# A change to a kernel

A Trainium2 kernel in Tile. Each change is traced through the code before it is run; then its result is given, and at the end why.

## The inputs

From the reference program:

~~~python
D_MODEL = 1024
BATCH = 1
SEQ = 256
DEPTH = 2
CHUNK = 64
Q_BLOCK = 128
HEAD_DIM = 64
N_HEADS_FOX = 6
N_HEADS_SB = 5
N_HEADS_DSA = 5
W_FOX = N_HEADS_FOX * HEAD_DIM
W_SB = N_HEADS_SB * HEAD_DIM
W_DSA = N_HEADS_DSA * HEAD_DIM
KV_LATENT = 128
N_IDX_HEADS = 4
IDX_DIM = 64
TOPK_MAX = 256
ROPE_THETA = 500000.0
ROPE_DIM = HEAD_DIM // 4
D_FF = 2816
N_BRANCH = 3
EPS = 1e-6
D_IN = 3 * W_FOX + N_HEADS_FOX + 3 * W_SB + W_DSA + KV_LATENT + N_IDX_HEADS * IDX_DIM + IDX_DIM + N_IDX_HEADS + N_BRANCH * D_MODEL
SWA_Q_HEADS = 8
SWA_KV_HEADS = 2
SWA_WINDOW = 128
MOBA_HEADS = 8
MOBA_BLOCK = 256
MOBA_TOPK = 3
MOBA_Q_CHUNK = 32
D_FF_2 = 4 * D_MODEL
ROPE_THETA_2 = 10000.0
NORM_EPS = 1e-6
NEG_INF = -1e30
SWA_Q_W = SWA_Q_HEADS * HEAD_DIM
SWA_KV_W = SWA_KV_HEADS * HEAD_DIM
MOBA_W = MOBA_HEADS * HEAD_DIM
IN_SPLITS = [SWA_Q_W, SWA_KV_W, SWA_KV_W, MOBA_W, MOBA_W, MOBA_W, D_MODEL, D_MODEL]
IN_W = int(sum(IN_SPLITS))
_drawn_inputs = setup_inputs
def setup_inputs(seed=0):
    out = dict(first_inputs(seed))
    for name, value in second_inputs(seed + 1).items():
        if name != "x":
            out[name + "_2"] = value
    return out
def setup_inputs(seed=0):
    import zlib
    import numpy as np
    out = dict(_drawn_inputs(seed))
    spreads = {}
    factors = {'g_kv_latent': 7.096,
     'g_idx_k': 3.031,
     'g_ffn2': 4.048,
     'g_final': 2.805,
     'rms_mix_2': 8.0,
     'q_norm_swa_2': 8.0,
     'k_norm_swa_2': 8.0,
     'q_norm_moba_2': 8.0,
     'k_norm_moba_2': 8.0,
     'swa_sinks_2': 8.0}
    for name, (base, spread) in spreads.items():
        noise = np.random.default_rng([zlib.crc32(name.encode()), seed]).standard_normal(out[name].shape)
        drawn = base * np.exp(spread * noise) if base else spread * noise
        out[name] = __import__('jax').numpy.asarray(drawn.astype(out[name].dtype))
    for name, factor in factors.items():
        out[name] = (out[name] * factor).astype(out[name].dtype)
    return out
~~~

## The kernel

This version passes the check below. Parts that the changes do not touch are left out, as marked.

~~~python
from contextlib import ExitStack
import concourse.bass as bass
import concourse.tile as tile
from concourse import mybir
from concourse._compat import with_exitstack
F32 = mybir.dt.float32
F32R = mybir.dt.float32r
BF16 = mybir.dt.bfloat16
I32 = mybir.dt.int32
AF = mybir.ActivationFunctionType
ALU = mybir.AluOpType
AX = mybir.AxisListType
PSUM = bass.MemoryType.PSUM
D = 1024
DFF = 2816
EPS = 1e-6
NEG = -1e30
BLOCKED = -3.0e38
# ... lines 19 to 26 stand in the diff
SKEW_1 = 6
JOB_GAP = 2
PREP_WAIT = 5
SEL_WAIT = 2
FIRST_GATES = 3
# ... lines 32 to 56 left out
def tile_kernel(ctx: ExitStack, tc: tile.TileContext, a, out, stages=99):
    nc = tc.nc
    V, S, T, G = nc.vector, nc.scalar, nc.tensor, nc.gpsimd
    def pool(name, bufs, **kw):
        return ctx.enter_context(tc.tile_pool(name=name, bufs=bufs, **kw))
    const = pool("const", 1)
    rawp = pool("rawp", NRAW)
    hip = pool("hip", NBUF)
    lop = pool("lop", NBUF)
    s8p = pool("s8p", NS8)
# ... lines 67 to 69 left out
    trp = pool("trp", 5, space=PSUM)
    dram = pool("dram", 1, space=bass.MemoryType.DRAM)
    ctx.enter_context(tc.manual_schedule())
    def slab8(shape, dt=F32):
        return s8p.tile(shape, dt, name="s8", tag="s8")
    spare = []
    def slab4():
        if not spare:
            both = slab8([128, 2, 4, 256])
            spare.append(both[:, 1])
            return both[:, 0]
        return spare.pop()
    def slab2(shape, dt=F32):
        return s2p.tile(shape, dt, name="s2", tag="s2")
    def bank():
        return trp.tile([128, 512], F32, name="tr")
# ... lines 86 to 88 left out
    def bc(ap, shape):
        return ap.to_broadcast(shape)
    def tk(t):
        return slice(t * 128, (t + 1) * 128)
    x = [const.tile([128, D], F32, name=f"x{t}") for t in range(2)]
    ident = const.tile([128, 128], F32, name="ident")
    cols = const.tile([128, NCOLS], F32, name="cols")
# ... lines 96 to 102 stand in the diff
    modd = [dram.tile([12, 512], F32, name=f"modd{l}") for l in range(2)]
# ... lines 104 to 110 stand in the diff
    def setup_late():
        yield 10
        S.activation(csil, cols[:, COLS["c_2"]:COLS["c_2"] + 8], AF.Silu)
        spawn(chores())
        mk = slab2([128, 3, 128])
# ... lines 116 to 118 left out
        for dst, src in ((tri, a["tri"]), (mk, a["masks"]), (rope1, a["rope1"]), (pi, a["pos"]), (inv, bc(a["inv"][None, :], [128, 32]))):
            nc.sync.dma_start(out=dst, in_=src)
            yield 2
        for l in range(2):
            for c, n, nm in ((0, 6, "b_forget"), (8, 8, "swa_sinks_2"), (32, 64, "g_idx_k")):
# ... lines 124 to 130 stand in the diff
        V.tensor_copy(pf, pi)
        w = slab2([128, 3, 2, 32])
        ang, n, nh = w[:, 0], w[:, 1], w[:, 2]
        for t in range(2):
            V.tensor_scalar(ang[:, t], inv, pf[:, t:t + 1], None, op0=ALU.mult)
        for first in (True, False):
            V.tensor_scalar(n, ang, 0.15915494309189535, MAGIC, op0=ALU.mult, op1=ALU.add)
            V.tensor_scalar(n, n, -MAGIC, None, op0=ALU.add)
            if first:
                V.tensor_scalar(nh, n, 1.0 / 4096, MAGIC, op0=ALU.mult, op1=ALU.add)
                V.tensor_scalar(nh, nh, -MAGIC, 4096.0, op0=ALU.add, op1=ALU.mult)
                V.tensor_sub(n, n, nh)
            for c in TWO_PI:
                if first:
                    V.scalar_tensor_tensor(ang, nh, -c, ang, op0=ALU.mult, op1=ALU.add)
                V.scalar_tensor_tensor(ang, n, -c, ang, op0=ALU.mult, op1=ALU.add)
            yield 2
        V.tensor_scalar(nh, ang, 1.5707963267948966, None, op0=ALU.add)
        V.tensor_scalar(n, nh, PI, -6.283185307179586, op0=ALU.is_gt, op1=ALU.mult)
# ... lines 150 to 154 left out
        spawn(launcher())
    chains = []
    jobs = []
    def spawn(gen):
        chains.append([0, gen])
# ... lines 160 to 168 left out
    def launcher():
        while True:
            kind = next((k for k in jobs if k[0]()), None)
            while kind is not None and kind[2]:
                spawn(kind[2].pop(0)())
                yield kind[1]
            if kind is not None:
                jobs.remove(kind)
            yield 1
    def transposes(src, n=128):
        pt = trp.tile([128, 4, 128], F32, name="tr")
        for i, s in enumerate(src):
            T.transpose(pt[:n, i, :], s, ident)
        return pt
    def chunks(src, k):
        return [src[:, i * 128:(i + 1) * 128] for i in range(k)]
    class HT:
        def __init__(self, sizes=None):
            self.q, self.done = {}, set()
            self.at = [(i, j) for i, n in enumerate(sizes or [4] * 8) for j in range(n)]
        def tile(self, i):
            if i not in self.q:
                self.q[i] = slab8([128, 4, 2, 256], F32R)
            return self.q[i][:, :, 0], self.q[i][:, :, 1]
        def put(self, i, t, src, n=4):
            h, l = self.tile(i)
            S.activation(h[:, :n, tk(t)], src, AF.Copy)
            yield 1
            V.tensor_sub(l[:, :n, tk(t)], src, h[:, :n, tk(t)].bitcast(F32))
            self.done |= {(i, j, t) for j in range(n)}
        def ready(self, kc, t):
            return (*self.at[kc], t) in self.done
        def get(self, kc, t, p):
# ... lines 202 to 210 stand in the diff
            self.ps = {}
            self.cols = [(n0, 0, n)] if second is None else [(n0, 0, n // 2), (second, n // 2, n // 2)]
            self.rows = [min(128, K - k) for k in range(0, K, 128)]
        def needs(self, t):
            return (t,)
        def multiply(self, t, ps, k, hi, lo):
            pr = self.rows[k]
            ps = ps[:, :self.n]
            xh, xl = self.h.get(k, t, pr)
# ... lines 220 to 237 stand in the diff
            self.kind, self.A, self.sh, self.gB = kind, A, sh, gB
            self.y = {}
            self.hT = HT()
            w = const.tile([128, 2, 8], F32, name=f"prep{len(preps)}")
# ... lines 242 to 244 left out
        def square(self, t, nh, o=0):
            S.activation(slab2([128, 512], BF16), x[t][:, nh * 512:(nh + 1) * 512], AF.Square, scale=1.0 / 32,
                         accum_out=self.ms[:, t, o + nh:o + nh + 1])
        def rsqrt(self, t):
            ms = self.ms[:, t]
            V.tensor_scalar(ms[:, 0:1], ms[:, 0:1], ms[:, 1:2], EPS, op0=ALU.add, op1=ALU.add)
            G.tensor_tensor(self.r[t], ms[:, 0:1], nhalf[:, 0:1], op=ALU.pow)
        def half(self, t, nh):
# ... lines 253 to 255 left out
            if self.kind == 1:
# ... lines 257 to 259 left out
                yield from self.put(t, nh, xs)
                return
            if self.kind == "final":
                V.tensor_tensor(xs, xs, self.gB[nh], op=ALU.mult)
                self.square(t, nh, 2)
            y = self.y[t, nh] = slab2([128, 512])
            V.tensor_tensor(y, xs, self.A[nh], op=ALU.mult)
# ... lines 267 to 291 left out
        def put(self, t, nh, src):
            pt = transposes(chunks(src, 4))
# ... lines 294 to 330 left out
        ps = bank()
# ... lines 332 to 352 left out
    held = []
# ... lines 354 to 361 left out
    def plan_ffn(l, prep, w_gu, w_down, nxt, before_down=None):
        sizes = [4, 4, 4, 4, 4, 2]
        aT = HT(sizes)
        for j in range(6):
            n, c0 = sizes[j] * 128, sum(sizes[:j]) * 128
            sg = {}
            def silu(t, ps, n=n, sg=sg):
                sg[t] = slab2([128, 512])
                S.activation(sg[t][:, :n], ps[:, :n], AF.Silu, scale=prep.r[t])
                yield
            def mul(t, ps, n=n, sg=sg, j=j):
                act = slab2([128, 512])
                V.scalar_tensor_tensor(act[:, :n], ps[:, :n], prep.r[t], sg.pop(t)[:, :n], op0=ALU.mult, op1=ALU.mult)
                yield ACT_WAIT
                pt = transposes(chunks(act, n // 128))
                yield 1
                yield from aT.put(j, t, pt[:, :n // 128], n // 128)
            def both(t, ps, silu=silu, mul=mul):
                yield from silu(t, ps[:, 0:256])
                yield from mul(t, ps[:, 256:512])
            if n == 256:
                plan.append(Block(w_gu[l], D, c0, 512, prep.hT, both, second=DFF + c0))
            else:
                plan.append(Block(w_gu[l], D, c0, n, prep.hT, silu, skew=SKEW_1 * (j == 0)))
                plan.append(Block(w_gu[l], D, DFF + c0, n, prep.hT, mul))
        if before_down:
            before_down()
        for nh in range(2):
            def add(t, ps, nh=nh):
                xs = x[t][:, nh * 512:(nh + 1) * 512]
                V.scalar_tensor_tensor(xs, ps, 0.5, xs, op0=ALU.mult, op1=ALU.add)
                yield from nxt.half(t, nh)
            if nh and nxt.kind == "final":
# ... lines 395 to 412 stand in the diff
            if sink is None:
                V.tensor_scalar(ngm[:, t:t + 1], mx[:, t:t + 1], sc, None, op0=ALU.mult)
# ... lines 415 to 423 stand in the diff
        yield 1
        if sink is not None:
            V.tensor_add(sm, sm, es)
        V.reciprocal(mx, sm)
        for t, (c0, w) in enumerate(TS):
            V.tensor_scalar(P[:, c0:c0 + w], P[:, c0:c0 + w], mx[:, t:t + 1], None, op0=ALU.mult)
        yield P_WAIT
        pt = transposes(chunks(P, 3))
        yield 1
# ... lines 433 to 456 stand in the diff
            S.activation(hi[:n, h // 2], ps[:n, 0:256], AF.Copy)
            yield 1
            V.tensor_sub(lo[:n, h // 2], ps[:n, 0:256], hi[:n, h // 2].bitcast(F32))
            self.got += len(held)
    def plan_mixer(l, prep, nxt):
        w = a["w_in"][l]
        hT, r = prep.hT, prep.r
        F = {}
        flags = set()
        def rope(v, t, heads):
            s = slab2([128, 2, 6, 16])
            z = v[:, :, 0:16]
            for cs in range(2):
                V.tensor_tensor(s[:, cs, :heads], z, bc(rope1[:, t, cs, None, :], [128, heads, 16]), op=ALU.mult)
            V.tensor_sub(v[:, :, 0:8], s[:, 0, :heads, 0:8], s[:, 1, :heads, 8:16])
            V.tensor_add(v[:, :, 8:16], s[:, 0, :heads, 8:16], s[:, 1, :heads, 0:8])
# ... lines 473 to 478 stand in the diff
            wi = F["wi"][:, t]
            iT = F["iT"]
            I = slab2([128, 512])
            S.activation(I[:, 0:448], ps[:, 0:448], AF.Copy, scale=r[t])
            S.activation(wi[:, 0:4], ps[:, 448:452], AF.Copy, scale=r[t])
            yield 1
            if t == 0:
                for u in range(2):
                    V.tensor_scalar(r8[u], r[u], 0.125, None, op0=ALU.mult)
            jk = slab2([128, 128])
            ms = wi[:, 4:6]
            V.scalar_tensor_tensor(jk, I[:, 0:128], 1.0 / 128, I[:, 0:128], op0=ALU.mult, op1=ALU.mult, accum_out=ms[:, 0:1])
            V.scalar_tensor_tensor(jk[:, :64], I[:, 384:448], 1.0 / 64, I[:, 384:448], op0=ALU.mult, op1=ALU.mult, accum_out=ms[:, 1:2])
            V.tensor_scalar(ms, ms, EPS, None, op0=ALU.add)
            G.tensor_tensor(wi[:, 6:8], ms, nhalf[:, 0:2], op=ALU.pow)
            yield 2
            V.scalar_tensor_tensor(I[:, 384:448], I[:, 384:448], wi[:, 7:8], rowb[:, l, 32:96], op0=ALU.mult, op1=ALU.mult)
            rope(I[:, 128:448].rearrange("p (h d) -> p h d", d=64), t, 5)
            V.tensor_copy(I[:, 448:512], I[:, 384:448])
            yield 2
            pt = transposes(chunks(I, 4))
# ... lines 500 to 506 stand in the diff
        def index_scores():
# ... lines 508 to 531 stand in the diff
            for _ in range(8):
                for t, (c0, wd) in enumerate(TS):
                    m8 = small.tile([128, 8], F32, name="m8")
                    V.max(out=m8, in_=acc[:, c0:c0 + wd])
                    V.match_replace(out=acc[:, c0:c0 + wd], in_to_replace=m8, in_values=acc[:, c0:c0 + wd], imm_value=TAKEN)
                    yield 1
            F["sel"] = slab2([128, 384], BF16)
            V.tensor_scalar(F["sel"], acc, -3.2e38, NEG, op0=ALU.is_gt, op1=ALU.mult)
            yield SEL_WAIT
            flags.add("sel")
        yc = Pairs(5)
        def qc(t, ps):
            Q = slab2([128, 512])
            S.activation(Q[:, 0:320], ps[:, 0:320], AF.Copy, scale=r[t])
            while ("idx", t) not in flags:
                yield 1
# ... lines 548 to 553 stand in the diff
            rk = F["wi"][:, t, 6:7]
            S.activation(Q[:, 320:384], kv[:, 0:64], AF.Copy, scale=rk)
            S.activation(F["vc"][:, t], kv[:, 64:128], AF.Copy, scale=rk)
            yield 1
            rope(Q[:, 0:384].rearrange("p (h d) -> p h d", d=64), t, 6)
            V.tensor_copy(Q[:, 384:448], Q[:, 320:384])
            V.tensor_copy(Q[:, 448:512], Q[:, 320:384])
# ... lines 561 to 588 stand in the diff
            def f(t, ps):
                F[name, t] = slab2([128, 512])
                S.activation(F[name, t][:, :n], ps[:, :n], AF.Copy, scale=r[t])
# ... lines 592 to 620 stand in the diff
            yield from vf(t, ps)
            if t == 0:
                return
            yield 1
            f = small.tile([128, 2, 6], F32, name="f")
            fa = small.tile([128, 2, 6], F32, name="fa")
            for u in range(2):
                V.tensor_add(f[:, u], F["va", u][:, 384:390], rowb[:, l, 0:6])
            yield 2
            S.activation(fa, f, AF.Abs)
            S.activation(fa, fa, AF.Exp, scale=-1.0)
            S.activation(fa, fa, AF.Ln, bias=1.0)
# ... lines 633 to 635 left out
            V.tensor_scalar(f, f, 8.0, None, op0=ALU.mult)
            yield 5
            ps = bank()
            T.matmul(ps[:, 0:6], tri[:, 0:128], f[:, 0], start=True, stop=True)
            T.matmul(ps[:, 8:14], tri[:, 128:256], f[:, 0], start=True, stop=False)
            T.matmul(ps[:, 8:14], tri[:, 0:128], f[:, 1], start=False, stop=True)
# ... lines 642 to 644 left out
            flags.add("c8")
        def qa(t, ps):
            if t == 0:
                F["qe"], F["qo"] = slab4(), slab4()
                G.memset(F["qe"][64:128, 0:3], 0.0)
                G.memset(F["qo"][0:64, 0:3], 0.0)
                G.memset(F["qe"][64:65, 0:3], 1.0)
                G.memset(F["qo"][0:1, 0:3], 1.0)
            z = slab2([128, 384])
            S.activation(z, ps[:, :384], AF.Copy, scale=r[t])
            yield 3
            pt = transposes(chunks(z, 3))
            yield 1
            S.activation(F["qe"][0:64, 0:3, tk(t)], pt[0:64, 0:3], AF.Copy)
            V.tensor_copy(F["qo"][64:128, 0:3, tk(t)], pt[64:128, 0:3])
            flags.add(("qa", t))
        def ka(t, ps):
            if t == 0:
                F["ke"], F["ko"] = slab4(), slab4()
            ze, zo = slab2([128, 3, 128]), slab2([128, 3, 128])
            G.memset(ze[:, :, 64:128], 0.0)
            G.memset(zo[:, :, 0:64], 0.0)
            kv = ps[:, :384].rearrange("p (h e d) -> p h e d", e=2, d=64)
            S.activation(ze[:, :, 0:64], kv[:, :, 0], AF.Copy, scale=r[t])
            S.activation(zo[:, :, 64:128], kv[:, :, 1], AF.Copy, scale=r[t])
            while "c8" not in flags:
# ... lines 671 to 675 left out
            for z, nm in ((ze, "ke"), (zo, "ko")):
                pt = transposes([z[:, i] for i in range(3)])
                yield 1
                S.activation(F[nm][:, 0:3, tk(t)], pt[:, 0:3], AF.Copy)
            flags.add(("ka", t))
# ... lines 681 to 688 stand in the diff
        plan.append(Block(w, D, 1798, 320, hT, value("vb", 320)))
        plan.append(Block(w, D, 2118, 320, hT, qc))
        plan.append(Block(w, D, 768, 390, hT, va))
        plan.append(Block(w, D, 1158, 320, hT, sb_side("qb", r8)))
        plan.append(Block(w, D, 1478, 320, hT, sb_side("kb", r)))
        plan.append(Block(w, D, 0, 384, hT, qa))
# ... lines 695 to 703 stand in the diff
        def gate(i, nh):
            def f(t, ps):
                gates[i, nh, t] = slab2([128, 512])
                S.activation(gates[i, nh, t], ps, AF.Copy, scale=r[t])
                yield
            plan.append(Block(w, D, 2890 + i * D + nh * 512, 512, hT, f))
        for nh in range(2):
# ... lines 711 to 713 left out
            plan_merge(nh, ((yc, a["w_up_dsa"][l], 320, 2), (yb, a["w_up_sb"][l], 320, 1), (ya, a["w_up_fox"][l], 384, 0)), gates, mT)
        for nh in range(2):
            def add(t, ps, nh=nh):
                xs = x[t][:, nh * 512:(nh + 1) * 512]
                V.tensor_add(xs, ps, xs)
                yield from nxt.half(t, nh)
            plan.append(Block(a["w_out"][l], D, nh * 512, 512, mT, add))
        plan.append(busy.clear)
    def plan_merge(nh, branches, gates, mT):
# ... lines 723 to 729 left out
        plan.append(lambda: spawn(sigmoids()))
        for j, (y, wu, K, i) in enumerate(branches):
            def f(t, ps, i=i, j=j):
                g = gates.pop((i, nh, t))
# ... lines 734 to 738 left out
                if j == len(branches) - 1:
                    yield MERGE_WAIT
                    pt = transposes(chunks(mg.pop(t), 4))
# ... lines 742 to 760 left out
    def plan_mix2(l, prep, nxt, F, before_out):
        w = a["w_in_2"][l]
        hT = prep.hT
        flags = set()
# ... lines 765 to 780 left out
        def q_side(name, i):
            def f(t, ps):
                if t == 0:
                    F[name] = slab4()
                    F[name, "r"] = const.tile([128, 2, 2, 8], F32, name=f"{name}r{l}")
                rr = F[name, "r"][:, t]
                z = slab2([128, 512])
                S.activation(z, ps, AF.Copy)
                yield from moments(z, 8, rr[:, 0])
# ... lines 790 to 792 left out
                V.tensor_scalar(rr[:, 1], rr[:, 0], -0.125, None, op0=ALU.mult)
                V.tensor_scalar(rr[:, 0], rr[:, 0], 0.125, None, op0=ALU.mult)
                pt = transposes(chunks(y.rearrange("p h a b -> p (h a b)"), 4))
                yield 1
                S.activation(F[name][:, :, tk(t)], pt, AF.Copy)
                flags.add((name, t))
            return f
        def normed(src, heads, t, i, y):
# ... lines 801 to 803 left out
            S.activation(z, src, AF.Copy)
            yield from moments(z, heads, rr[:, :heads])
            yield 2
            V.tensor_tensor(xn[:, :heads], xn[:, :heads], bc(rr[:, :heads, None], [128, heads, 64]), op=ALU.mult)
# ... lines 808 to 814 stand in the diff
            yield from normed(ps[:, 0:128], 2, t, 1, y[:, 0:2])
            V.tensor_copy(y[:, 4:6], bc(y[:, 0:1], [128, 2, 2, 32]))
            V.tensor_copy(y[:, 6:8], bc(y[:, 1:2], [128, 2, 2, 32]))
# ... lines 818 to 834 stand in the diff
            S.activation(F["vb", t], ps, AF.Copy)
            flags.add(("vb", t))
            yield
# ... lines 838 to 859 stand in the diff
                gates[i, nh, t] = slab2([128, 512])
                S.activation(gates[i, nh, t], ps, AF.Copy)
                yield
            plan.append(Block(w, D, 2304 + i * D + nh * 512, 512, hT, f))
        plan.append(Block(w, D, 0, 512, hT, q_side("qa", 0), skew=SKEW_2))
        plan.append(jobs2)
        plan.append(Block(w, D, 512, 256, hT, ka))
        plan.append(Block(w, D, 1792, 512, hT, vb))
        plan.append(Block(w, D, 768, 512, hT, q_side("qb", 2)))
        plan.append(Block(w, D, 1280, 512, hT, kb))
# ... lines 870 to 873 left out
        for nh in range(2):
            plan_merge(nh, ((ya, a["w_o_swa_2"][l], 512, 0), (yb, a["w_o_moba_2"][l], 512, 1)), gates, mT)
        plan.append(lambda: mod_row(gt, l, 2))
        plan.append(before_out)
        plan_res(a["w_out_2"][l], D, mT, gt, nxt)
        plan.append(busy.clear)
    def plan_res(w, K, hT, gt, nxt, cuts=(0, 512, 1024)):
        for c, e in zip(cuts, cuts[1:]):
            def add(t, ps, c=c, e=e):
                xs = x[t][:, c:e]
                tmp = slab2([128, 512])[:, :e - c]
                V.tensor_tensor(tmp, ps[:, :e - c], gt[c // 512][:, c % 512:c % 512 + e - c], op=ALU.mult)
                V.tensor_add(xs, xs, tmp)
                if nxt == "out":
                    nc.sync.dma_start(out=out[0, tk(t), c:e], in_=xs)
                elif nxt:
                    yield from nxt(t, c // 512)
# ... lines 891 to 893 left out
            plan.append(Block(w, K, c, e - c, hT, add))
    def plan_mlp2(l, prep, gt, nxt, before_down=None, cuts=(0, 512, 1024)):
        for part in range(2):
            uT = HT()
            for j in range(4):
                def up(t, ps, j=j, uT=uT):
                    u = slab2([128, 512])
                    S.activation(u, ps, AF.Relu)
                    S.activation(u, u, AF.Square)
                    yield UP_WAIT
# ... lines 904 to 927 stand in the diff
    F2 = [{}, {}]
    p_ffn = [Prep(1, gcol("g_ffn1", 0))]
    p = p_ffn[0]
    for l in range(2):
# ... lines 932 to 947 left out
        plan_ffn(l, p, a["w_ffn2_gu"], a["w_ffn2_down"], q, (lambda q=q: (plan_tables(0, F2[0]), plan.append(lambda: (mod_row(q.A, 0, 1), mod_row(q.sh, 0, 0))))) if l else None)
        plan.append("stage")
        p = q
    for l in range(2):
        gt = []
        q = Prep(2, [], [])
        plan_mix2(l, p, (lambda t, nh, q=q: q.half(t, nh)), F2[l], lambda l=l, q=q, gt=gt: (mod_row(q.A, l, 4), mod_row(q.sh, l, 3), mod_row(gt, l, 5)))
# ... lines 955 to 993 left out
        raw = rawp.tile([128, 4, 512], F32, name="raw")
# ... lines 995 to 1007 left out
    def emit_split(pi, lo_part):
# ... lines 1009 to 1012 left out
        hi, lo = parts[pi]
# ... lines 1014 to 1048 left out
        for _ in half1:
# ... lines 1050 to 1068 left out
        for _ in half0:
# ... lines 1070 to 1074 left out
    for ui, (pi, t) in enumerate(units):
# ... lines 1076 to 1090 left out
        hi, lo = parts[pi]
# ... lines 1092 to 1096 left out
        if t == 1:
            parts.pop(pi)
            freed += 1
        split_step(min(pi + LEAD, freed + NBUF - 1, len(pieces) - 1))
    for _ in range(60):
        step()
    if stages < 99:
        for t in range(2):
            nc.sync.dma_start(out=out[0, tk(t), :], in_=x[t])
# ... lines 1106 to 1108 left out
def host_arrays(inputs):
# ... lines 1110 to 1113 left out
    for l in range(2):
        for k in ("g_ffn1", "g_mix", "g_ffn2", "g_kv_latent"):
            v = np.asarray(inputs[k])[l].reshape(-1, 128).T
# ... lines 1117 to 1120 left out
    arr["pos"] = np.ascontiguousarray(np.asarray(inputs["positions_2"]).reshape(2, 128).T)
    i = np.arange(128)
    arr["ident"] = np.eye(128, dtype=f32)
    le = (i[:, None] <= i[None, :]).astype(f32)
    arr["tri"] = np.concatenate([le, np.ones((128, 128), f32), -(i[:, None] >= i[None, :]).astype(f32),
# ... lines 1126 to 1133 stand in the diff
    cs = np.stack([np.cos(ang), np.sin(ang)], axis=1).astype(f32)
    cs = np.concatenate([cs, cs], axis=-1)
    arr["rope1"] = np.ascontiguousarray(cs.reshape(2, 128, 2, 16).transpose(1, 0, 2, 3))
    arr["inv"] = (f32(10000.0) ** (-np.arange(32, dtype=f32) / f32(32))).astype(f32)
    return arr
def kernel(**inputs):
    import concourse.bacc as _bacc
    from concourse.bass_utils import run_bass_kernel_spmd as _run
# ... lines 1142 to 1146 left out
    out = nc.dram_tensor("out_0_dram", (1, 256, D), F32, kind="ExternalOutput").ap()
# ... lines 1148 to 1151 left out
~~~

## The check

Each version is built for the chip and then run in the instruction-level simulator with its race detector on. The run must end, and the outputs must be finite and agree with the reference within bounds. A version can fail by a data race, a semaphore race, a deadlock, NaN or inf, wrong values, a read of memory that it has not written, or a refusal by the build. The simulator fills memory that was never written with NaN and refuses most reads of bytes that still belong to an earlier tile. Tile gives a tile its slot at its first write; tiles of one tag take their slots in the order in which the code first writes them, while other ready work may be reordered; a deadlock over slots is found when the kernel is built.

## Change 1, to the kernel above

~~~diff
--- before.py
+++ after.py
@@ -19,8 +19,8 @@
 TAKEN = -3.4e38
 MAGIC = 12582912.0
 NBUF = 8
-NRAW = 4
-NS8 = 7
+NRAW = 3
+NS8 = 8
 NS2 = 18
 LEAD = 6
 SKEW_2 = 7
@@ -96,7 +96,8 @@
     tri = const.tile([128, 512], F32, name="tri")
     nhalf = const.tile([128, 32], F32, name="nhalf")
     identb = const.tile([128, 128], BF16, name="identb")
-    masks = const.tile([128, 3, 128], BF16, name="masks")
+    masks = const.tile([128, 5, 128], BF16, name="masks")
+    trir = const.tile([128, 2, 128], F32R, name="trir")
     rope1 = const.tile([128, 2, 2, 16], F32, name="rope1")
     sin2 = const.tile([128, 2, 2, 32], F32, name="sin2")
     mods = [dram.tile([12, 512], F32, name=f"mods{l}") for l in range(2)]
@@ -104,7 +105,7 @@
     one = const.tile([128, 32], F32, name="one")
     csil = const.tile([128, 8], F32, name="csil")
     rowb = const.tile([128, 2, 96], F32, name="rowb")
-    CAUSAL, STRICT_T, PREV = 0, 1, 2
+    ZERO, CAUSAL, PREV, STRICT_T = 0, 1, 2, 4
     def gcol(name, l):
         c = COLS[name, l]
         return cols[:, c:c + 8]
@@ -124,7 +125,11 @@
                 nc.sync.dma_start(out=rowb[:, l, c:c + n], in_=row(nm, l, n))
                 yield 2
         yield 8
-        V.tensor_copy(masks, mk)
+        V.memset(masks[:, 0], 0.0)
+        V.tensor_copy(masks[:, 1:3], mk[:, 0:2])
+        V.tensor_copy(masks[:, 3], mk[:, 0])
+        V.tensor_copy(masks[:, 4], mk[:, 2])
+        V.tensor_copy(trir, tri[:, 256:512].rearrange("p (a b) -> p a b", a=2))
         V.tensor_copy(identb, ident)
         for l in range(2):
             V.tensor_scalar(rowb[:, l, 16:24], rowb[:, l, 8:16], -1.0, None, op0=ALU.mult)
@@ -202,9 +207,6 @@
             i, j = self.at[kc]
             q = self.q[i]
             return q[:p, j, 0, tk(t)], q[:p, j, 1, tk(t)]
-        def both(self, kc):
-            i, j = self.at[kc]
-            return self.q[i][:, j]
     class Block:
         def __init__(self, ap, K, n0, n, h, after, skew=0, second=None):
             self.ap, self.K, self.n0, self.n, self.h, self.after, self.skew = ap, K, n0, n, h, after, skew
@@ -220,18 +222,6 @@
             T.matmul(ps, xh, hi, start=(k == 0), stop=False)
             T.matmul(ps, xh, lo, start=False, stop=False)
             T.matmul(ps, xl, hi, start=False, stop=(k == len(self.rows) - 1))
-    class Turned(Block):
-        def needs(self, j):
-            return (0, 1)
-        def multiply(self, j, ps, k, hi, lo):
-            both = self.h.both(k)
-            xh, xl = both[:, 0], both[:, 1]
-            for i in range(2):
-                o = ps[:, i * 256:i * 256 + 256]
-                c = slice((2 * j + i) * 128, (2 * j + i + 1) * 128)
-                T.matmul(o, hi[:, c], xh, start=(k == 0 and i == 0), stop=False, skip_group_check=True)
-                T.matmul(o, hi[:, c], xl, start=False, stop=False, skip_group_check=True)
-                T.matmul(o, lo[:, c], xh, start=False, stop=(k == len(self.rows) - 1), skip_group_check=True)
     plan = []
     class Prep:
         def __init__(self, kind, A=None, sh=None, gB=None):
@@ -395,18 +385,19 @@
                 plan.append(lambda: busy.append(1))
             plan.append(Block(w_down[l], DFF, nh * 512, 512, aT, add))
     TS = ((0, 128), (128, 256))
-    def softmax_head(qT, kT, masked, scale, deliver, sink=None):
-        sp = bank()
-        for t, (c0, w) in enumerate(TS):
-            adds = [m for m in masked if m[0] == t]
-            T.matmul(sp[:, c0:c0 + w], qT[:, tk(t)], kT[:, 0:w], start=True, stop=not adds)
-            for i, (_, o, mw, m) in enumerate(adds):
-                T.matmul(sp[:, c0 + o:c0 + o + mw], identb, m, start=False, stop=(i == len(adds) - 1))
-        yield 1
+    PLAIN = masks[:, CAUSAL], masks[:, ZERO:CAUSAL + 1].rearrange("p a b -> p (a b)")
+    WINDOW = masks[:, CAUSAL], masks[:, PREV:PREV + 2].rearrange("p a b -> p (a b)")
+    def pair_scores(q, kz, n):
+        sp = [bank().rearrange("p (e k) -> p e k", e=2) for _ in range(2)]
+        T.matmul(sp[0][:, :n, 0:128], q[:, tk(0)], kz[:, :n, 0:128], start=True, stop=True)
+        T.matmul(sp[1][:, :n], q[:, tk(1)], kz[:, :n], start=True, stop=True)
+        return [(sp[0][:, e, 0:128], sp[1][:, e]) for e in range(n)]
+    def softmax_head(sp, mask, scale, deliver, sink=None):
         st = small.tile([128, 8], F32, name="st")
         mx, ngm, sm, es = st[:, 0:2], st[:, 2:4], st[:, 4:6], st[:, 6:8]
+        P = slab2([128, 384])
         for t, (c0, w) in enumerate(TS):
-            V.tensor_reduce(mx[:, t:t + 1], sp[:, c0:c0 + w], axis=AX.X, op=ALU.max)
+            V.tensor_tensor_reduce(P[:, c0:c0 + w], sp[t], mask[t], 1.0, -3.0e38, op0=ALU.add, op1=ALU.max, accum_out=mx[:, t:t + 1])
         for t in range(2):
             sc = scale if isinstance(scale, float) else scale(t)[1]
             sc = -sc if isinstance(scale, float) else sc
@@ -415,9 +406,8 @@
             else:
                 V.tensor_scalar(ngm[:, t:t + 1], mx[:, t:t + 1], sc, sink[1], op0=ALU.mult, op1=ALU.min)
         yield 1
-        P = slab2([128, 384])
         for t, (c0, w) in enumerate(TS):
-            S.activation(P[:, c0:c0 + w], sp[:, c0:c0 + w], AF.Exp, bias=ngm[:, t:t + 1],
+            S.activation(P[:, c0:c0 + w], P[:, c0:c0 + w], AF.Exp, bias=ngm[:, t:t + 1],
                          scale=scale if isinstance(scale, float) else scale(t)[0], accum_out=sm[:, t:t + 1])
         if sink is not None:
             S.activation(es, ngm, AF.Exp, bias=sink[0])
@@ -433,24 +423,37 @@
         PT = slab2([128, 384])
         S.activation(PT, pt[:, 0:3].rearrange("p a b -> p (a b)"), AF.Copy)
         yield PT_WAIT
-        yield from deliver(PT)
+        yield from deliver(PT[:, 0:256], PT[:, 256:384])
+    def softmax_pair(h0, n, q, kz, head):
+        sp = pair_scores(q, kz, n)
+        yield 1
+        for e in range(n):
+            spawn(head(h0 + e, sp[e]))
+            yield JOB_GAP
+    def zeroed(kz):
+        G.memset(kz[64:128, :, 0], 0.0)
+        G.memset(kz[0:64, :, 1], 0.0)
+        return kz
+    def put_zeroed(kz, t, pt):
+        S.activation(kz[0:64, :, 0, tk(t)], pt[0:64], AF.Copy)
+        V.tensor_copy(kz[64:128, :, 1, tk(t)], pt[64:128])
     class Pairs(HT):
         def __init__(self, heads):
             super().__init__()
             self.n, self.held, self.got = heads, [], 0
         def ready(self, kc, t):
             return self.got == self.n
-        def put_head(self, h, PT, v0, v1):
-            self.held.append((PT, v0, v1))
+        def put_head(self, h, P0, P1, v0, v1):
+            self.held.append((P0, P1, v0, v1))
             if h % 2 == 0 and h < self.n - 1:
                 return
             held, self.held = self.held, []
             ps = bank()
             halves = [(ps[o:o + 64], *e) for o, e in zip((0, 64), held)]
-            for p, PT, v0, v1 in halves:
-                T.matmul(p[:, 0:256], v0, PT[:, 0:256], start=True, stop=False)
-            for p, PT, v0, v1 in halves:
-                T.matmul(p[:, 128:256], v1, PT[:, 256:384], start=False, stop=True)
+            for p, P0, P1, v0, v1 in halves:
+                T.matmul(p[:, 0:256], v0, P0, start=True, stop=False)
+            for p, P0, P1, v0, v1 in halves:
+                T.matmul(p[:, 128:256], v1, P1, start=False, stop=True)
             n = 64 * len(held)
             hi, lo = self.tile(0)
             yield 1
@@ -473,6 +476,7 @@
         def idx(t, ps):
             if t == 0:
                 F["iT"] = slab4()
+                F["ikz"] = zeroed(slab2([128, 1, 2, 256]))
                 F["wi"] = const.tile([128, 2, 8], F32, name=f"wi{l}")
                 F["wkv"] = slab2([128, 128])
                 nc.sync.dma_start(out=F["wkv"], in_=a["w_kv_up"][l])
@@ -500,7 +504,8 @@
             yield 1
             c = COLS["g_kv_latent", l]
             S.activation(iT[:, 3, tk(t)], pt[:, 0], AF.Copy, scale=cols[:, c:c + 1])
-            S.activation(iT[:, 0:3, tk(t)], pt[:, 1:4], AF.Copy)
+            S.activation(iT[:, 0:2, tk(t)], pt[:, 1:3], AF.Copy)
+            put_zeroed(F["ikz"], t, pt[:, 3:4])
             flags.add(("idx", t))
             if t == 1:
                 spawn(index_scores())
@@ -508,24 +513,22 @@
             yield 1
             iT = F["iT"]
             acc = slab2([128, 384])
-            sps, rls = {}, {}
-            for i in range(6):
-                if i < 4:
-                    o = (i % 2) * 64
-                    sps[i] = bank()
+            for j in range(2):
+                sp = [bank().rearrange("p (e k) -> p e k", e=2) for _ in range(2)]
+                T.matmul(sp[0][:, :, 0:128], iT[:, j, tk(0)], F["ikz"][:, 0, :, 0:128], start=True, stop=True)
+                T.matmul(sp[1], iT[:, j, tk(1)], F["ikz"][:, 0], start=True, stop=True)
+                yield 1
+                rl = slab2([128, 2, 128]), slab2([128, 2, 256])
+                S.activation(rl[0], sp[0][:, :, 0:128], AF.Relu)
+                S.activation(rl[1], sp[1], AF.Relu)
+                yield 1
+                for e in range(2):
                     for t, (c0, wd) in enumerate(TS):
-                        T.matmul(sps[i][:, c0:c0 + wd], iT[o:o + 64, i // 2, tk(t)], iT[o:o + 64, 2, 0:wd], start=True, stop=True)
-                if 1 <= i < 5:
-                    rls[i - 1] = slab2([128, 384])
-                    S.activation(rls[i - 1], sps.pop(i - 1)[:, 0:384], AF.Relu)
-                if i >= 2:
-                    rl = rls.pop(i - 2)
-                    for t, (c0, wd) in enumerate(TS):
-                        A, c = acc[:, c0:c0 + wd], F["wi"][:, t, i - 2:i - 1]
-                        if i == 2:
-                            V.tensor_scalar(A, rl[:, c0:c0 + wd], c, None, op0=ALU.mult)
+                        A, c = acc[:, c0:c0 + wd], F["wi"][:, t, 2 * j + e:2 * j + e + 1]
+                        if j == e == 0:
+                            V.tensor_scalar(A, rl[t][:, e], c, None, op0=ALU.mult)
                         else:
-                            V.scalar_tensor_tensor(A, rl[:, c0:c0 + wd], c, A, op0=ALU.mult, op1=ALU.add)
+                            V.scalar_tensor_tensor(A, rl[t][:, e], c, A, op0=ALU.mult, op1=ALU.add)
                 yield 1
             for t, (c0, wd) in enumerate(TS):
                 V.memset(acc[0:64, c0 + wd - 64:c0 + wd], BLOCKED)
@@ -548,6 +551,7 @@
             if t == 0:
                 F["qcT"] = slab4()
                 F["vc"] = slab2([128, 2, 64])
+                F["kcz"] = zeroed(slab2([128, 1, 2, 256]))
             kv = bank()
             T.matmul(kv[:, 0:128], F["iT"][:, 3, tk(t)], F["wkv"], start=True, stop=True)
             yield 1
@@ -561,28 +565,36 @@
             yield 2
             pt = transposes(chunks(Q, 4))
             yield 1
-            S.activation(F["qcT"][:, :, tk(t)], pt, AF.Copy)
+            S.activation(F["qcT"][:, 0:3, tk(t)], pt[:, 0:3], AF.Copy)
+            put_zeroed(F["kcz"], t, pt[:, 3:4])
             flags.add(("qc", t))
-        def dsa_head(h):
-            o = (h % 2) * 64
-            sel, vc, qcT = F["sel"], F["vc"], F["qcT"]
-            return softmax_head(qcT[o:o + 64, h // 2], qcT[o:o + 64, 3],
-                                [(0, 0, 128, sel[:, 0:128]), (1, 0, 256, sel[:, 128:384])], 0.125,
-                                lambda PT: yc.put_head(h, PT, vc[:, 0], vc[:, 1]))
+        def dsa_pair(h0):
+            sel, vc = F["sel"], F["vc"]
+            return softmax_pair(h0, min(2, 5 - h0), F["qcT"][:, h0 // 2], F["kcz"][:, 0],
+                                lambda h, sp: softmax_head(sp, (sel[:, 0:128], sel[:, 128:384]), 0.125,
+                                                           lambda P0, P1: yc.put_head(h, P0, P1, vc[:, 0], vc[:, 1])))
         yb = Pairs(5)
         r8 = [prep.ms[:, t, 6:7] for t in range(2)]
         def sb_side(name, scale):
             def f(t, ps):
                 if t == 0:
-                    F[name] = slab4()
+                    if name == "qb":
+                        F[name] = zeroed(slab8([128, 3, 2, 256]))
+                    else:
+                        F[name] = slab4()
+                        G.memset(F[name][64:128, 2], 0.0)
                 z = slab2([128, 320])
                 S.activation(z, ps[:, :320], AF.Copy, scale=scale[t])
                 yield 3
                 pt = transposes(chunks(z, 2))
                 T.transpose(pt[:64, 2], z[:, 256:320], ident)
                 yield 1
-                S.activation(F[name][:, 0:2, tk(t)], pt[:, 0:2], AF.Copy)
-                S.activation(F[name][:64, 2, tk(t)], pt[:64, 2], AF.Copy)
+                if name == "qb":
+                    S.activation(F[name][0:64, :, 0, tk(t)], pt[0:64, 0:3], AF.Copy)
+                    V.tensor_copy(F[name][64:128, 0:2, 1, tk(t)], pt[64:128, 0:2])
+                else:
+                    S.activation(F[name][:, 0:2, tk(t)], pt[:, 0:2], AF.Copy)
+                    S.activation(F[name][:64, 2, tk(t)], pt[:64, 2], AF.Copy)
                 flags.add((name, t))
             return f
         def value(name, n):
@@ -592,29 +604,45 @@
                 flags.add((name, t))
                 yield
             return f
-        def sb_head(h):
-            o = (h % 2) * 64
-            q_, k_ = F["qb"][o:o + 64, h // 2], F["kb"][o:o + 64, h // 2]
-            z = bank()
-            T.matmul(z[:, 0:256], k_[:, 0:128], q_[:, 0:256], start=True, stop=False)
-            T.matmul(z[:, 0:128], identb, masks[:, STRICT_T], start=False, stop=False)
-            T.matmul(z[:, 256:384], k_[:, 128:256], q_[:, 128:256], start=False, stop=False)
-            T.matmul(z[:, 256:384], identb, masks[:, STRICT_T], start=False, stop=True)
-            yield 1
-            e = slab2([128, 384])
-            S.activation(e, z[:, 0:384], AF.Abs)
-            S.activation(e, e, AF.Exp, scale=-1.0)
-            S.activation(e, e, AF.Ln, bias=1.0)
+        def sb_pair(h0):
+            n = min(2, 5 - h0)
+            qz, k_ = F["qb"][:, h0 // 2], F["kb"][:, h0 // 2]
+            z = [bank().rearrange("p (e q) -> p e q", e=2) for _ in range(2)]
+            strict = bc(masks[:, STRICT_T, None, :], [128, n, 128])
+            z0, z1 = z[0][:, :n], z[1][:, :n, 0:128]
+            T.matmul(z0, k_[:, 0:128], qz[:, :n], start=True, stop=False)
+            T.matmul(z0[:, :, 0:128], identb, strict, start=False, stop=True)
+            T.matmul(z1, k_[:, 128:256], qz[:, :n, 128:256], start=True, stop=False)
+            T.matmul(z1, identb, strict, start=False, stop=True)
+            yield 1
+            es, his, los = [], [], []
+            for zi, w in ((z0, 256), (z1, 128)):
+                e = slab2([128, 2, w])[:, :n]
+                S.activation(e, zi, AF.Abs)
+                S.activation(e, e, AF.Exp, scale=-1.0)
+                S.activation(e, e, AF.Ln, bias=1.0)
+                es.append(e)
+                yield 1
+            for zi, e, w in ((z0, es[0], 256), (z1, es[1], 128)):
+                hi, lo = (slab2([128, 2, w], F32R)[:, :n] for _ in range(2))
+                V.scalar_tensor_tensor(e, zi, 0.0, e, op0=ALU.max, op1=ALU.add)
+                S.activation(hi, e, AF.Copy)
+                V.tensor_sub(lo, e, hi.bitcast(F32))
+                his.append(hi)
+                los.append(lo)
             yield 2
-            V.scalar_tensor_tensor(e, z[:, 0:384], 0.0, e, op0=ALU.max, op1=ALU.add)
-            yield 1
-            T.matmul(z[:, 0:384], tri[:, 256:384], e, start=False, stop=False, skip_group_check=True)
-            T.matmul(z[:, 128:256], tri[:, 384:512], e[:, 256:384], start=False, stop=True, skip_group_check=True)
-            yield 1
-            at = slab2([128, 384])
-            S.activation(at, z[:, 0:384], AF.Exp)
-            yield 1
-            yield from yb.put_head(h, at, F["vb", 0][:, h * 64:(h + 1) * 64], F["vb", 1][:, h * 64:(h + 1) * 64])
+            for part in (his, los):
+                T.matmul(z0, trir[:, 0], part[0], start=False, stop=False, skip_group_check=True)
+                T.matmul(z1, trir[:, 0], part[1], start=False, stop=part is los, skip_group_check=True)
+                T.matmul(z0[:, :, 128:256], trir[:, 1], part[1], start=False, stop=part is los, skip_group_check=True)
+            yield 1
+            at = slab2([128, 2, 256])[:, :n], slab2([128, 2, 128])[:, :n]
+            S.activation(at[0], z0, AF.Exp)
+            S.activation(at[1], z1, AF.Exp)
+            yield 1
+            for i in range(n):
+                h = h0 + i
+                yield from yb.put_head(h, at[0][:, i], at[1][:, i], F["vb", 0][:, h * 64:(h + 1) * 64], F["vb", 1][:, h * 64:(h + 1) * 64])
         ya = Pairs(6)
         vf = value("va", 390)
         def va(t, ps):
@@ -681,8 +709,8 @@
         def begin():
             busy.append(1)
             S.preload_act_table_set("natural_log_exp_and_others")
-            jobs.append((lambda: "sel" in flags and have("qc")(), JOB_GAP, [lambda h=h: dsa_head(h) for h in range(5)]))
-            jobs.append((have("qb", "kb", "vb"), 3, [lambda h=h: sb_head(h) for h in range(5)]))
+            jobs.append((lambda: "sel" in flags and have("qc")(), 2 * JOB_GAP, [lambda h=h: dsa_pair(h) for h in (0, 2, 4)]))
+            jobs.append((have("qb", "kb", "vb"), 6, [lambda h=h: sb_pair(h) for h in (0, 2, 4)]))
             jobs.append((have("qa", "ka", "va"), JOB_GAP, [lambda h=h: fox_head(h) for h in range(6)]))
         plan.append(begin)
         plan.append(Block(w, D, 2438, 452, hT, idx, skew=SKEW_1))
@@ -695,9 +723,13 @@
         plan.append(Block(w, D, 384, 384, hT, ka))
         def fox_head(h):
             e = "eo"[h % 2]
-            return softmax_head(F["q" + e][:, h // 2], F["k" + e][:, h // 2],
-                                [(0, 0, 128, masks[:, CAUSAL]), (1, 128, 128, masks[:, CAUSAL])], 0.125,
-                                lambda PT: ya.put_head(h, PT, F["va", 0][:, h * 64:(h + 1) * 64], F["va", 1][:, h * 64:(h + 1) * 64]))
+            q, k_ = F["q" + e][:, h // 2], F["k" + e][:, h // 2]
+            sp = bank()
+            for t, (c0, w) in enumerate(TS):
+                T.matmul(sp[:, c0:c0 + w], q[:, tk(t)], k_[:, 0:w], start=True, stop=True)
+            yield 1
+            yield from softmax_head((sp[:, 0:128], sp[:, 128:384]), PLAIN, 0.125,
+                                    lambda P0, P1: ya.put_head(h, P0, P1, F["va", 0][:, h * 64:(h + 1) * 64], F["va", 1][:, h * 64:(h + 1) * 64]))
         def have(*names):
             return lambda: all((n, t) in flags for n in names for t in range(2))
         gates, mT = {}, HT()
@@ -808,7 +840,7 @@
             rotated(xn[:, :heads], heads, t, i, y)
         def ka(t, ps):
             if t == 0:
-                F["ka"] = slab4()
+                F["ka"] = zeroed(slab4().rearrange("p (c e) k -> p c e k", e=2))
                 F["va"] = slab2([128, 2, 128])
             S.activation(F["va"][:, t], ps[:, 128:256], AF.Copy)
             y = slab2([128, 8, 2, 32])
@@ -818,17 +850,17 @@
             yield ROPE_WAIT
             pt = transposes(chunks(y[:, 4:8].rearrange("p h a b -> p (h a b)"), 2))
             yield 1
-            S.activation(F["ka"][:, 0:2, tk(t)], pt[:, 0:2], AF.Copy)
+            put_zeroed(F["ka"], t, pt[:, 0:2])
             flags.add(("ka", t))
         def kb(t, ps):
             if t == 0:
-                F["kb"] = slab4()
+                F["kb"] = zeroed(slab8([128, 4, 2, 256]))
             y = slab2([128, 8, 2, 32])
             yield from normed(ps, 8, t, 3, y)
             yield ROPE_WAIT
             pt = transposes(chunks(y.rearrange("p h a b -> p (h a b)"), 4))
             yield 1
-            S.activation(F["kb"][:, :, tk(t)], pt, AF.Copy)
+            put_zeroed(F["kb"], t, pt)
             flags.add(("kb", t))
         def vb(t, ps):
             F["vb", t] = slab2([128, 512])
@@ -838,22 +870,21 @@
         ya, yb = Pairs(8), Pairs(8)
         def scales(name, h):
             return lambda t: (F[name, "r"][:, t, 0, h:h + 1], F[name, "r"][:, t, 1, h:h + 1])
-        def swa_head(h):
-            o, g = (h % 2) * 64, (h // 4) * 64
-            return softmax_head(F["qa"][o:o + 64, h // 2], F["ka"][o:o + 64, h // 4],
-                                [(0, 0, 128, masks[:, CAUSAL]), (1, 0, 128, masks[:, PREV]), (1, 128, 128, masks[:, CAUSAL])],
-                                scales("qa", h), lambda PT: ya.put_head(h, PT, F["va"][:, 0, g:g + 64], F["va"][:, 1, g:g + 64]),
-                                sink=(rowb[:, l, 8 + h:9 + h], rowb[:, l, 16 + h:17 + h]))
-        def moba_head(h):
-            o = (h % 2) * 64
-            return softmax_head(F["qb"][o:o + 64, h // 2], F["kb"][o:o + 64, h // 2],
-                                [(0, 0, 128, masks[:, CAUSAL]), (1, 128, 128, masks[:, CAUSAL])], scales("qb", h),
-                                lambda PT: yb.put_head(h, PT, F["vb", 0][:, h * 64:(h + 1) * 64], F["vb", 1][:, h * 64:(h + 1) * 64]))
+        def swa_pair(h0):
+            g = (h0 // 4) * 64
+            return softmax_pair(h0, 2, F["qa"][:, h0 // 2], F["ka"][:, h0 // 4],
+                                lambda h, sp: softmax_head(sp, WINDOW, scales("qa", h),
+                                                           lambda P0, P1: ya.put_head(h, P0, P1, F["va"][:, 0, g:g + 64], F["va"][:, 1, g:g + 64]),
+                                                           sink=(rowb[:, l, 8 + h:9 + h], rowb[:, l, 16 + h:17 + h])))
+        def moba_pair(h0):
+            return softmax_pair(h0, 2, F["qb"][:, h0 // 2], F["kb"][:, h0 // 2],
+                                lambda h, sp: softmax_head(sp, PLAIN, scales("qb", h),
+                                                           lambda P0, P1: yb.put_head(h, P0, P1, F["vb", 0][:, h * 64:(h + 1) * 64], F["vb", 1][:, h * 64:(h + 1) * 64])))
         def have(*names):
             return lambda: all((n, t) in flags for n in names for t in range(2))
         jobs2 = lambda: (
-            jobs.append((have("qa", "ka"), JOB_GAP, [lambda h=h: swa_head(h) for h in range(8)])),
-            jobs.append((have("qb", "kb", "vb"), JOB_GAP, [lambda h=h: moba_head(h) for h in range(8)])))
+            jobs.append((have("qa", "ka"), 2 * JOB_GAP, [lambda h=h: swa_pair(h) for h in (0, 2, 4, 6)])),
+            jobs.append((have("qb", "kb", "vb"), 2 * JOB_GAP, [lambda h=h: moba_pair(h) for h in (0, 2, 4, 6)])))
         gates, mT, gt = {}, HT(), []
         def gate(i, nh):
             def f(t, ps):
@@ -904,24 +935,8 @@
                     pt = transposes(chunks(u, 4))
                     yield 1
                     yield from uT.put(j, t, pt)
-                def up_turned(e, ps, j=j, uT=uT):
-                    u = slab2([128, 2, 256])
-                    two = slice(2 * e, 2 * e + 2)
-                    hi, lo = uT.tile(j)
-                    p2 = ps.rearrange("p (i t) -> p i t", i=2)
-                    S.activation(u, p2, AF.Relu)
-                    yield 1
-                    V.scalar_tensor_tensor(u, p2, 0.0, u, op0=ALU.max, op1=ALU.mult)
-                    yield 1
-                    S.activation(hi[:, two], u, AF.Copy)
-                    yield 1
-                    V.tensor_sub(lo[:, two], u, hi[:, two].bitcast(F32))
-                    uT.done |= {(j, 2 * e + i, t) for i in range(2) for t in range(2)}
                 w, c = a["w_up_2"][l], part * 2048 + j * 512
-                if c < 1024:
-                    plan.append(Block(w, D, c, 512, prep.hT, up, skew=SKEW_2 * (c == 0)))
-                else:
-                    plan.append(Turned(w, D, c, 512, prep.hT, up_turned))
+                plan.append(Block(w, D, c, 512, prep.hT, up, skew=SKEW_2 * (c == 0)))
             if part and before_down:
                 before_down()
             plan_res(a["w_down_2"][l][part * 2048:(part + 1) * 2048], 2048, uT, gt, nxt if part else None, cuts if part else (0, 512, 1024))
@@ -1126,8 +1141,8 @@
                                  -np.ones((128, 128), f32)], axis=1)
     m = np.zeros((128, 3, 128), f32)
     m[:, 0][i[None, :] > i[:, None]] = NEG
-    m[:, 1][i[:, None] >= i[None, :]] = NEG
-    m[:, 2][i[None, :] <= i[:, None]] = NEG
+    m[:, 1][i[None, :] <= i[:, None]] = NEG
+    m[:, 2][i[:, None] >= i[None, :]] = NEG
     arr["masks"] = m
     inv1 = f32(500000.0) ** (-np.arange(0, 16, 2, dtype=f32) / f32(16))
     ang = np.arange(256, dtype=f32)[:, None] * inv1[None, :]
~~~

### Trace

1. The hunks, in diff order.
 - Constants: `NRAW` 4 to 3, `NS8` 7 to 8.
 - Consts: `masks` grows to five blocks, `trir` [128,2,128] F32R is new, and the mask indices are renumbered.
 - `setup_late`: fills `masks` from `mk` and `trir` from `tri`.
 - `HT.both`, `Turned` and `up_turned` go; every up block uses `up`.
 - `softmax_head` takes scores, adds the mask on Vector and writes `P`.
 - `pair_scores`, `softmax_pair`, `zeroed` and `put_zeroed` are new. `put_head` takes two operands.
 - `idx` and `index_scores`: new `ikz` in tag s2, and two banks per pair.
 - DSA: `kcz` in s2. SB: `qb` is a full slab8, `kb` a slab4, and `sb_pair` uses two banks and eight s2 tiles.
 - Job lists call pairs; `fox_head` builds its own scores.
 - Second mixer: `ka` is a rearranged slab4 and `kb` a slab8.
 - Host: mask planes 1 and 2 swap.

2. SBUF. One raw tile is 4*512*4 = 8192 B and one s8 tile is 4*2*256*4 = 8192 B, so the two constants cancel. `masks` grows by 2*128*2 = 512 B and `trir` adds 1024 B. The total cannot be formed because the `hip` and `lop` shapes are left out; growth is 1.5 KiB.

3. Do the mask indices still name the right planes? Host plane 0 is causal, plane 1 is `i[None, :] <= i[:, None]` (previous-block window), plane 2 is `i[:, None] >= i[None, :]` (strict transposed). The copies give masks[1]=causal, [2]=window, [3]=causal, [4]=strict, [0]=0. `PLAIN[1]` is planes 0,1 = zero then causal, as in the old (1, 128, 128) entry. `WINDOW[1]` is planes 2,3 = window then causal. `STRICT_T` = 4. All match. `PLAIN` is only a view when built; the contents are written in `setup_late`, at the place where `masks` was written before.

4. `softmax_head`. `tensor_tensor_reduce(P, sp[t], mask[t], 1.0, -3.0e38, add, max)` has one PSUM input (scores) and one SBUF input (bf16 mask), within the Trainium skill's PSUM page limit of one PSUM tensor input for VectorE. Shapes are 128 and 256 columns on all three operands, for the pair banks, the single fox bank and `sel`. The start value -3.0e38 lies below -1e30, so the maximum is right. Exp then runs in place on `P`, whose 384 columns are both written. Masked entries give exp of about -1e29, which is 0.

5. Is anything read from a zeroed tile that nobody wrote? `zeroed` writes rows 64..127 of e=0 and rows 0..63 of e=1; `put_zeroed` writes the complement for t=0 and t=1.
 - `ikz` and `kcz`: shape [128,1,2,256], source `pt[:, 3:4]`, so [64,1,128] on both sides.
 - `kcz`: chunk 3 holds the key twice, from `Q[:, 384:448]` and `Q[:, 448:512]`. The last pair h0=4 has n=1 and e=0; query rows 64..127 of chunk 2 hold the key at `Q[:, 320:384]`, finite, times zeros.
 - `qb`: chunk 2, e=1, rows 64..127 is unwritten. `sb_pair(4)` takes `qz[:, :1]`, so it is never read.
 - `kb` rows 64..127 of chunk 2: zeroed by `G.memset(F[name][64:128, 2], 0.0)`.
 - `iT[:, 2]`: unwritten now, but `index_scores` reads only j = 0, 1, and `qc` reads chunk 3.
 - `qcT[:, 3]`: unwritten, and `h0 // 2` stops at 2.
 - `ka` in the second mixer: chunks 0 and 1 carry each key head twice, and the [128,4,256] half becomes [128,2,2,256]. `kb` chunk j carries heads 2j and 2j+1, matching query chunk `h0 // 2`.

6. `index_scores` by hand. At j=0, e=0 and 1 use weights 0 and 1; at j=1, weights 2 and 3. The first trip writes A because `j == e == 0`. `rl[0]` is [128,2,128] and `rl[1]` [128,2,256], 2 KiB at most, which fits an s2 slot.

7. `sb_pair` arithmetic. z0 holds key block 0 against 256 queries, with the strict mask on 0:128; z1 holds key block 1 against queries 128:256. After softplus, `trir[:, 0]` goes on both and `trir[:, 1]` applied to part[1] goes on `z0[:, :, 128:256]`: the three old products, done for hi and lo. `trir` holds 0 and -1 only, exact in F32R.

8. Do the has_written bits hold in those banks? Each bank has exactly one `start=True`, covering all columns later added to (512 in z0, 256 in z1 for n=2; half for n=1). Vector and Scalar accesses do not change the bits, as the Trainium skill's PSUM page says, so the later `start=False` matmuls add. The moving width is at most 512 fp32, one bank. `strict` repeats with step 0 only as a read. In `fox_head` the second start clears bits after the first group is complete.

9. Does the odd number of slab4 calls exhaust s8? In mixer 0 the calls are iT, qcT, kb, qe, qo, ke, ko: seven. The half beside ko stays in `spare` and is taken by the next layer's iT, so that slot lives across the FFNs. FFN: 8 slots less 1 leave 7, the old number. Mixer 0 peak before ya: hT 2, qb, kb/qe, qo/ke, ko, yc, yb = 8. When yb comes, the iT/qcT tile has had its last score matmul; when ya comes, qb is finished. At the merge: hT 2, ko 1, y 3, mT 2 = 8.

10. Mixer 1 starts with the spare: iT, then qcT+kb, qb, qe+qo, ke+ko, with hT 2; once iT is released, yc and yb make eight. Second mixer, layer 0: hT 2, tabs, qa/ka, qb/spare, kb, ya = 7, and yb follows the last read of tabs; mT's tiles follow the release of kb and qa/ka. In the MLP: hT 2, spare 1, uT 4 = 7. These close.

11. PSUM bank tiles, 5 slots. A softmax pair holds two banks until the second head's reduce, four steps. `sb_pair` holds two from its start until `S.activation(at[1], z1, AF.Exp)`, six steps later, and Tensor must write them again, so a sixth live bank in that span could be a real cycle, if the other three banks too cannot be freed without work behind it. The job gap is 6, so successive pairs meet only at the edge. Two z banks, one block transpose and one or two from DSA tails give 4 or 5. The step loop's exact interleaving is left out, so this remains thin but shows no overflow.

12. s2, 18 slots. Long-lived tiles of the mixer itself before the gates, those of `chores` not counted: vc, kcz, sel, vb 2, va 2 = 7; ikz is dead after the index scores. `sb_pair` peaks at 6 (two e with four hi/lo, then four with two at). With two to four DSA P/PT tiles and one projection tile, 16 to 18. Later vc, kcz and sel go while ze/zo and gates arrive. The plan lines that place the gates are left out; no printed count passes 18.

13. `put_head` order. Both heads of a pair run the same yields, two steps apart, so `held` gets even then odd. The SB pair delivers in a loop. `P0` is 256 wide and `P1` 128 in every caller, `at[1][:, i]` included.

14. Removing `Turned` leaves `Block.needs` and the regular `up`, which marks `uT.done` through `put` for each t. The skew applies only at c == 0, as before. No printed line still uses `both` of HT.

15. Weighing. Values, masks, shapes and initialisation close. The remaining exposure is slot pressure in s2 and in the five PSUM banks around `sb_pair`, which would show as a build-time deadlock. The riskiest new access is the late matmul into z0 and z1; their `start=True` over all columns and the job gap of 6 close it on the printed lines. The forecast is a pass.

Verdict before the run: it passes the check (chance of passing: 70 in 100).

### Result

The version passed the check.

## Why change 1 passed

A near version deadlocked:

~~~text
DeadlockException: Deadlock detected!
Tile raw_2840 (needed by I-2841, InstDMACopy from kernel.py::1016) is waiting for a slot of tag 'raw' (without tag= or offset=, a tile's tag is its name) of pool 'rawp' (bufs=4); all of that tag's slots are held by raw_2494, raw_2575, raw_2659, raw_2743.
Tile s8_2727 (needed by I-2817, InstActivation from kernel.py::707) is waiting for a slot of tag 's8' (without tag= or offset=, a tile's tag is its name) of pool 's8p' (bufs=7); all of that tag's slots are held by s8_1565, s8_1707, s8_2300, s8_2409, s8_2561, s8_2617, s8_2755.
[cut]
~~~

From that version to this one:

~~~diff
--- before.py
+++ after.py
@@ -20,6 +20,6 @@
 MAGIC = 12582912.0
 NBUF = 8
-NRAW = 4
-NS8 = 7
+NRAW = 3
+NS8 = 8
 NS2 = 18
 LEAD = 6
@@ -612,7 +612,7 @@
             z0, z1 = z[0][:, :n], z[1][:, :n, 0:128]
             T.matmul(z0, k_[:, 0:128], qz[:, :n], start=True, stop=False)
-            T.matmul(z0[:, :, 0:128], identb, strict, start=False, stop=False)
+            T.matmul(z0[:, :, 0:128], identb, strict, start=False, stop=True)
             T.matmul(z1, k_[:, 128:256], qz[:, :n, 128:256], start=True, stop=False)
-            T.matmul(z1, identb, strict, start=False, stop=False)
+            T.matmul(z1, identb, strict, start=False, stop=True)
             yield 1
             es, his, los = [], [], []
~~~

The tight resource is the `s8` tag, and `NS8 = 8` keeps it right. Before the change, iT, qcT, qb, kb, qe, qo, ke and ko were eight halves in four tiles. Now `zeroed(slab8([128, 3, 2, 256]))` gives qb a whole tile, and the seven remaining halves need four more in layer 0: five in all. With iT/qcT released, the other four, two hT tiles, yc and yb make the peak of eight.

The near version had `NS8 = 7`. Its message shows an Activation waiting for `s8_2727` while seven tiles hold the tag. Counting lines through the diff puts that write at `S.activation(F[nm][:, 0:3, tk(t)], pt[:, 0:3], AF.Copy)` in the fox `ka`. The holders likely are two hT tiles, qb, kb/qe, qo/ke, yc and yb (`s8_2755`), seven in all, and the waiting tile is likely ko's; the message does not name them. The `raw` wait is likely a consequence: weight tiles cannot be freed behind the stalled work.

The deciding rule, from the message, is that a first write needs a free slot of its tag. `NRAW = 3` pays for the slot, 8192 B each. The two `stop` edits change no tile or slot. The passing kernel before this change was protected by its four packed tiles.

On a chip. No chip run of this version is shown, and a pass in the simulator leaves that open.

The trace in hindsight. The forecast was right. Step 9 decided it: its mixer 0 count of eight, with yb among them, equals `NS8 = 8` and explains why seven failed. Step 10 reaches the same eight for mixer 1.
Step 7 is false in "the three old products": the old code had two matmuls, one 384 columns wide and one of 128; the new code has three per part.
Step 15 is false in "The remaining exposure is slot pressure in s2 and in the five PSUM banks": `s8` fills to exactly eight of eight, and one slot fewer deadlocked.
Steps 11 and 12 rested on left-out lines and estimates ("16 to 18"); the pass settles those doubts for build and simulator. The SBUF total of step 2 is settled too.

To carry over. When a change gives one operand a whole slot that it used to share, recount the live tiles of that tag at the peak, leftover halves included, and compare the count with the pool's `bufs`.
